# A change to a kernel

A Trainium2 kernel in Tile. Each change is traced through the code before it is run; then its result is given, and at the end why.

## The inputs

From the reference program:

~~~python
D_MODEL = 1024
BATCH = 1
SEQ = 128
DEPTH = 2
DEC_BATCH = 1
DEC_SEQ = 512
PAST_LEN = 128
GRID_W = 64
EPS = 1e-6
MLA_HEADS = 4
Q_LORA = 384
KV_LORA = 256
QK_NOPE = 128
QK_ROPE = 64
V_HEAD = 128
MLA_WIDTH = MLA_HEADS * V_HEAD
ROPE_BASE = 10000.0
Q_BLOCK = 128
LRU_WIDTH = 512
LRU_BLOCKS = 4
LRU_BLOCK = LRU_WIDTH // LRU_BLOCKS
CONV_W = 4
CONV_LEFT = 2
LRU_C = 8.0
IN_COLS = Q_LORA + KV_LORA + QK_ROPE + 2 * LRU_WIDTH
IN_SPLITS = (Q_LORA, Q_LORA + KV_LORA, Q_LORA + KV_LORA + QK_ROPE, Q_LORA + KV_LORA + QK_ROPE + LRU_WIDTH)
POOL_WINDOWS = (2, 4, 8, 16)
POOL_GROUP = D_MODEL // len(POOL_WINDOWS)
PEER_HEADS = 8
N_KEYS = 128
N_EXPERTS = N_KEYS * N_KEYS
PEER_DKEY = 256
PEER_TOPK = 16
PEER_CHUNK = 128
kernel_name = "hybrid_diffusion_mla_rglru_pool_peer_step"
~~~

The reference program's inputs, by name, type and shape:

~~~text
x_prompt: float32 [1, 128, 1024]
x_sample: float32 [1, 512, 1024]
cache_ckv_l0: float32 [1, 128, 256]
cache_krope_l0: float32 [1, 128, 64]
state_lru_l0: float32 [1, 2, 512]
c: float32 [1, 1024]
c_ctx: float32 [1024]
w_mod_l0: float32 [1024, 6144]
b_mod_l0: float32 [6144]
w_mod_l1: float32 [1024, 6144]
b_mod_l1: float32 [6144]
g_mix_l0: float32 [1024]
g_ffn_l0: float32 [1024]
g_mix_l1: float32 [1024]
g_ffn_l1: float32 [1024]
w_in_l0: float32 [1024, 1728]
g_q_l0: float32 [384]
w_uq_l0: float32 [384, 768]
g_kv_l0: float32 [256]
w_ukv_l0: float32 [256, 1024]
conv_w_l0: float32 [4, 512]
conv_b_l0: float32 [512]
w_rg_l0: float32 [2, 4, 128, 128]
b_rg_l0: float32 [2, 512]
w_ig_l0: float32 [2, 4, 128, 128]
b_ig_l0: float32 [2, 512]
lam_l0: float32 [2, 512]
w_o_l0: float32 [1024, 1024]
w_pool_l1: float32 [4, 256, 256]
s_pool_l1: float32 [1024]
peer_wq_l0: float32 [1024, 2048]
peer_keys_l0: float32 [8, 2, 128, 128]
peer_u_l0: float32 [16384, 1024]
peer_v_l0: float32 [16384, 1024]
peer_wq_l1: float32 [1024, 2048]
peer_keys_l1: float32 [8, 2, 128, 128]
peer_u_l1: float32 [16384, 1024]
peer_v_l1: float32 [16384, 1024]
g_final: float32 [1024]
~~~

## The kernel

This version passes the check below. Parts that the changes do not touch are left out, as marked.

~~~python
import math
import random
from contextlib import ExitStack
import numpy as np
import concourse.bass as bass
import concourse.tile as tile
from concourse import mybir
from concourse._compat import with_exitstack
F32 = mybir.dt.float32
F32R = mybir.dt.float32r
F16 = mybir.dt.float16
I32 = mybir.dt.int32
U32 = mybir.dt.uint32
AF = mybir.ActivationFunctionType
OP = mybir.AluOpType
AX = mybir.AxisListType
PSUM = bass.MemoryType.PSUM
DRAM = bass.MemoryType.DRAM
D = 1024
KD = D // 128
TP = 128
TS = 512
T = TP + TS
HT = T // 2
NB = 128
# ... lines 26 to 32 left out
GC = 16
NR = 8
V_ORDER = list(range(NB - NR, NB)) + list(range(NB - NR))
# ... lines 36 to 43 left out
class Plan:
# ... lines 45 to 52 left out
    def order(self, weight, shift, busy):
# ... lines 54 to 56 left out
        left, after = [0] * n, [[] for _ in range(n)]
# ... lines 58 to 63 left out
        idle, end, where, held, loaded = dict(busy), {}, {}, {}, None
        slots = {r: [0.0] * k for r, k in self.rings.items()}
        todo, out = [i for i in range(n) if not left[i]], []
        while todo:
            best = None
            for i in todo:
# ... lines 70 to 72 left out
                ring, only = take if isinstance(take, tuple) else (take, None)
                least = min(engines.values())
                for e, t in engines.items():
                    s = idle.get(e, 0.0)
# ... lines 77 to 89 left out
            _, i, e, s, t = best
            _, f, _, take, free, _, _, table = ops[i]
# ... lines 92 to 98 left out
            ring, only = take if isinstance(take, tuple) else (take, None)
# ... lines 100 to 111 left out
    def run(self, **busy):
# ... lines 113 to 115 left out
        for a in (0.0, 0.3, 0.3, 1.0):
            for w in (0.0, 0.01, 0.02, 0.05):
                shift = [a * rnd.random() for _ in range(n)]
                new = (*self.order(w, shift, busy), w, shift)
                best = min(best or new, new)
        for _ in range(400):
            shift = list(best[3])
            for _ in range(rnd.choice((1, 2, 4, 8, 16))):
# ... lines 124 to 127 left out
        for i, e in best[1]:
            self.ops[i][1](ENGINES.get(e))
ENGINES = {}
@with_exitstack
def tile_trunk(ctx: ExitStack, tc: tile.TileContext, a, o):
    nc = tc.nc
    V, G, S, PE, SP = nc.vector, nc.gpsimd, nc.scalar, nc.tensor, nc.sync
    ENGINES.update(V=V, G=G, S=S, PE=PE, SP=SP)
    pc = ctx.enter_context(tc.tile_pool(name="pc", bufs=1))
    pw = ctx.enter_context(tc.tile_pool(name="pw", bufs=1))
# ... lines 138 to 143 left out
    silu = pc.tile([128, 2, D], F32, name="silu")
# ... lines 145 to 150 left out
    def mod_chunks(l, pool, eng, order, bufs):
        for n in order:
            w = pool.tile([128, D], F32, name="wm", tag="wm", bufs=bufs)
            SP.dma_start(w, a[f"w_mod{l}"][n if l else n - 8])
            junk = pool.tile([128, D], F16, name="mjunk", tag="mjunk", bufs=1)
            for cc in range(2):
                eng.scalar_tensor_tensor(junk, w, 1.0, silu[:, cc], op0=OP.mult, op1=OP.mult,
                                         accum_out=mcol[:, l, n, cc:cc + 1])
                yield 1.15
    def mod_ops(plan, l, chunks, pool, tmp, late=0.0):
        done, loads = {}, []
        prev = []
        for n in chunks:
            w = {}
            def load(e, n=n, w=w):
                w[0] = tmp.tile([128, D], F32, name="wm", tag="wm", bufs=2)
# ... lines 167 to 171 left out
            for cc in range(2):
                pr = {}
                def mult(e, n=n, cc=cc, w=w, pr=pr):
                    if e is V:
                        junk = tmp.tile([128, D], F16, name="mjunk", tag="mjunk", bufs=1)
                        V.scalar_tensor_tensor(junk, w[0], 1.0, silu[:, cc], op0=OP.mult, op1=OP.mult,
                                               accum_out=mcol[:, l, n, cc:cc + 1])
                    else:
                        pr[0] = pool.tile([128, D], F32, name="mp", tag="mp", bufs=1)
# ... lines 181 to 189 left out
                ends.append(t)
            done[n] = ends
        return done
    def mod_finish(l, n0, n1):
        b = col(f"b_mod{l}")[:, n0:n1, None].to_broadcast([128, n1 - n0, 2])
        V.tensor_tensor(mcol[:, l, n0:n1], mcol[:, l, n0:n1], b, op=OP.add)
    def norm_cols(l, part):
        g = col(f"g_{'mix' if part == 0 else 'ffn'}{l}")[:, :, None].to_broadcast([128, KD, 2])
        sc = mcol[:, l, 24 * part + 8:24 * part + 16]
        V.scalar_tensor_tensor(sc, sc, 1.0, g, op0=OP.add, op1=OP.mult)
        return sc, mcol[:, l, 24 * part:24 * part + 8], mcol[:, l, 24 * part + 16:24 * part + 24]
    identf = pc.tile([128, 128], F32, name="identf")
    iota16 = pc.tile([128, 128], F16, name="iota16")
    ones = pc.tile([128, 128], F32, name="ones")
    perm = pc.tile([128, 128], F32, name="perm")
    eps = pc.tile([128, 1], F32, name="eps")
    warm = pc.tile([128, 1], F32, name="warm")
    G.iota(iota16, pattern=[[1, 128]], base=0, channel_multiplier=0,
           allow_small_or_imprecise_dtypes=True)
    G.memset(ones, 1.0)
    G.memset(eps, EPS)
    hh = pc.tile([128, KD, T], F32R, name="hh")
    hl = pc.tile([128, KD, T], F32R, name="hl")
    seq = []
    def add_seq(name, n, K, M, eng):
        for i in range(n) if isinstance(n, int) else n:
            seq.append((a[name][i], K, M, eng))
    add_seq("w_in", (0, 1, 2, 3, 8, 9, 10, 11, 12), 8, 128, "v")
    add_seq("w_kr", 1, 8, 128, "v")
    add_seq("w_in", (4, 5, 6, 7), 8, 128, "v")
    add_seq("w_uq", 6, 3, 128, "v")
    add_seq("w_uk", 4, 2, 128, "v")
    add_seq("w_uv", 1, 2, 512, "v")
    add_seq("w_o", 8, 8, 128, "g")
    for l in range(2):
# ... lines 225 to 233 stand in the diff
    st = {"load": 0, "split": 0, "get": 0}
    AHEAD = 3
    WB = 2
    def w_load():
        i = st["load"]
        if i < len(seq):
            ap, K, M, _ = seq[i]
            r = pw.tile([128, 1024], F32, name="wr", tag="wr", bufs=3)
            SP.dma_start(r[:, :K * M], ap if K == 1 else ap.rearrange("p k m -> p (k m)"))
            RAW[i] = r
            st["load"] += 1
    def w_hi():
        i = st["split"]
        while st["load"] <= i:
            w_load()
        _, K, M, eng = seq[i]
# ... lines 250 to 255 stand in the diff
        S.activation(hi[:, :n], RAW[i][:, :n], AF.Copy)
        SPLIT[i] = (hi, lo)
        st["split"] += 1
        return i
    def w_lo(i, eng=None):
        _, K, M, e = seq[i]
        n = K * M
        hi, lo = SPLIT[i]
        (eng or (V if e == "v" else G)).tensor_tensor(lo[:, :n], RAW.pop(i)[:, :n], hi[:, :n],
                                                      op=OP.subtract)
    def w_split():
        if st["split"] < len(seq):
            w_lo(w_hi())
    class Weights:
        def __init__(self, plan):
            self.plan, self.i, self.split = plan, st["get"], st["split"]
            self.last, self.uses, self.lo, self.arrive = [], {}, {}, {}
            self.ring = [i for i in range(self.i, self.split) if i not in EXTRA]
        def next(self):
            i, self.i = self.i, self.i + 1
            if i < self.split:
                return []
            deps = list(self.last)
            if i not in EXTRA:
                if len(self.ring) >= WB:
                    deps += self.uses.get(self.ring[-WB], [])
                self.ring.append(i)
            n = seq[i][1] * seq[i][2]
            if i in self.arrive:
                deps.append(self.arrive[i])
            elif i >= st["load"] and i - 3 in self.lo:
                deps.append(self.plan.add({"dma": 3.5}, lambda e: None, self.lo[i - 3]))
            h = self.plan.add({"S": 0.2 + n * 0.73e-3}, lambda e: w_hi(), *deps)
            self.last = [h]
            self.lo[i] = self.plan.add({"V": 0.1 + n * 1.04e-3, "G": 0.1 + n * 2.2e-3},
                                       lambda e: (w_lo(i, e), len(RAW) < 3 and w_load()), h)
            return [self.lo[i]]
        def used(self, *ops):
            self.uses[self.i - 1] = list(ops)
    def w_get(ahead=2):
        i = st["get"]
        st["get"] += 1
        while st["split"] < min(i + ahead, len(seq)):
            w_split()
        while st["load"] < min(i + 1 + AHEAD, len(seq)):
            w_load()
        _, K, M, _ = seq[i]
        hi, lo = SPLIT.pop(i)
        if K == 1:
            return hi, lo
        return (hi[:, :K * M].rearrange("p (k m) -> p k m", k=K),
                lo[:, :K * M].rearrange("p (k m) -> p k m", k=K))
# ... lines 308 to 326 left out
    class SumSq:
# ... lines 328 to 350 left out
        def mm(self, outs):
            while self.done < self.ready():
# ... lines 353 to 357 left out
    def rt_finish(pieces, width=D, recip=True):
# ... lines 359 to 368 left out
    def tsq(tmp):
        return lambda: tmp.tile([128, T], F32, name="sq", tag="t", bufs=4)
# ... lines 371 to 373 left out
    def sumsq(p_mm, tmp, src, K):
        ss, outs = ss_tile(p_mm)
        S.activation(warm, eps, AF.Sqrt)
        for k in range(K):
            sq = tmp.tile([128, T], F32, name="sq", tag="t", bufs=4)
# ... lines 379 to 382 left out
    def rstd2(tmp, ss, width):
        r = tmp.tile([128, T], F32, name="rt_", tag="rt", bufs=2)
# ... lines 385 to 389 left out
    def norm_ops(plan, tmp, A, B, rdy, cols_rdy, fine=0):
        out = {}
        for k in range(KD):
            t, xs, hs, ends = [], [], [], []
            for c0, c1 in ((0, HT), (HT, T)) if k < fine else ((0, T),):
                f = (c1 - c0) / T
                def scale(e, k=k, t=t, c0=c0, c1=c1):
                    if not t:
                        t.append(tmp.tile([128, T], F32, name="xn", tag="t", bufs=4))
# ... lines 399 to 412 left out
                def rest(e, k=k, t=t, c0=c0, c1=c1):
                    e.tensor_tensor(hl[:, k, c0:c1], t[0][:, c0:c1], hh[:, k, c0:c1], op=OP.subtract)
# ... lines 415 to 418 left out
                ends.append(plan.add(dve_pool(c1 - c0), rest, r))
# ... lines 420 to 423 left out
    def products(plan, p_mm, out, wts, RH, rdy, late, after):
# ... lines 425 to 427 left out
        for k in range(KD):
            for h, r in enumerate(rdy(k)):
                halves_ = (h,) if len(rdy(k)) == 2 else (0, 1)
                def f(e, k=k, halves_=halves_):
                    if not w:
                        w.extend(w_get(0))
# ... lines 434 to 460 left out
        V.tensor_scalar(s, z, 2.0, None, op0=OP.add)
        V.reciprocal(s, s)
        V.tensor_tensor(s, s, z, op=OP.mult)
        V.tensor_tensor(s2, s, s, op=OP.mult)
# ... lines 465 to 468 left out
        V.tensor_tensor(q, q, s, op=OP.mult)
        V.tensor_scalar(s, lam, -1.0, 0.0, op0=OP.mult, op1=OP.max)
        s8 = pc.tile([128, n], F32, name="s8")
        V.scalar_tensor_tensor(s8, q, 2.0, s, op0=OP.mult, op1=OP.add)
        V.tensor_scalar(s8, s8, -8.0, None, op0=OP.mult)
        return s8
    def mixer0(p_mm, tmp, gt, firsts):
        NK = TP + 128 + TS
# ... lines 477 to 479 left out
        RH = (halves(hh), halves(hl))
        with tc.tile_pool(name="pz", bufs=1) as pz:
            zc = pz.tile([128, 5, T], F32, name="zc", tag="zc", bufs=1)
            kv = pz.tile([128, 2, NK], F32, name="kv")
            kvf = tuple(t[:, 3:6].rearrange("p k t -> p (k t)")[:, :2 * NK]
                        .rearrange("p (k t) -> p k t", k=2) for t in (hh, hl))
            kvh, kvl = kvf
            with tc.tile_pool(name="pa", bufs=1) as pa:
# ... lines 488 to 490 left out
                cs = pa.tile([128, 2, TS], F32, name="cs")
# ... lines 492 to 494 left out
                with tc.tile_pool(name="plru", bufs=1) as pl:
                    UW = 2 + TP + 3 + TS + 1
# ... lines 497 to 503 left out
                    def project(K, t, deps=(), cut=None, late=1.0):
# ... lines 505 to 507 left out
                        for k0, k1 in ((0, cut), (cut, K)) if cut else ((0, K),):
                            def f(e, k0=k0, k1=k1):
                                if k0 == 0:
                                    r.append(p_mm.tile([128, 2, 512], F32, name="pp", tag="mm", bufs=3))
                                    r.append(w_get(0))
# ... lines 513 to 529 left out
                    for j in range(4):
# ... lines 531 to 535 left out
                        def pads(e, box=box):
                            box.append(pl.tile([128, UW], F32, name="uxp", tag="uxp", bufs=2))
                            for c0, c1 in ((0, 2), (2 + TP, 5 + TP), (5 + TP + TS, UW)):
                                G.memset(box[0][:, c0:c1], 0.0)
                        def inner(e, r=r, box=box):
                            evacuate(r, box[0][:, 2:2 + TP], box[0][:, 5 + TP:5 + TP + TS])
# ... lines 542 to 558 left out
                    def recurrence(d, jj, prev):
# ... lines 560 to 567 left out
                        for q in range(2):
                            j = 2 * jj + q
                            sg = []
                            for w, key, bn in ((0, "ga", "b_rg"), (1, "gi", "b_ig")):
                                r = []
                                def gate(e, w=w, j=j, r=r):
                                    r.append(p_mm.tile([128, 2, 512], F32, name="pg", tag="mm", bufs=3))
# ... lines 575 to 588 left out
                            def rest(e, q=q):
                                sq = tmp.tile([128, T], F32, name="lsq", tag="t", bufs=4)
                                V.tensor_tensor(sq, b["ga"][:, q], b["ga"][:, q], op=OP.mult)
                                V.scalar_tensor_tensor(b["th"][:, q], sq, 1.0, b["th"][:, q], op0=OP.add,
                                                       op1=OP.mult)
# ... lines 594 to 611 left out
                            rs = plan.add({"V": 1.5}, rest, de, take="t", free=(len(plan.ops),))
# ... lines 613 to 619 left out
                    def rms(src, deps, K, out):
                        sq, ss = [], []
                        def square(e, k):
                            sq.append(tmp.tile([128, T], F32, name="sq", tag="t", bufs=4))
# ... lines 624 to 632 left out
                        def root(e):
                            out.append(tmp.tile([128, T], F32, name="rt_", tag="rt", bufs=2))
# ... lines 635 to 644 left out
                    def rope(src, dst, dep, free=()):
# ... lines 646 to 649 left out
                        def turn(e):
                            t.append(tmp.tile([128, T], F32, name="rp", tag="t", bufs=4))
                            V.tensor_tensor(t[0][:, :TS], ps[0], cs[:, 1], op=OP.mult)
                            V.tensor_tensor(src(), src(), cs[:, 0], op=OP.mult)
                            V.tensor_tensor(dst(), src(), t[0][:, :TS], op=OP.add)
# ... lines 655 to 668 left out
                    def kr_out(e, r=r):
                        krt.append(tmp.tile([128, T], F32, name="kr", tag="t", bufs=4))
                        evacuate(r, krk[:, 0:TP], krt[0][:, :TS])
# ... lines 672 to 683 left out
                    rope(lambda: krt[0][:, :TS], lambda: krk[:, TP + 128:NK], krd, free=(krd,))
                    split = []
                    for j in range(3):
# ... lines 687 to 692 left out
                        split.append(plan.add(dve_pool(T), lambda e, j=j: e.tensor_tensor(
                            hl[:, j], cq[:, j], hh[:, j], op=OP.subtract), h))
                    kvn = []
                    for j in range(2):
# ... lines 697 to 703 left out
                        plan.add(dve_pool(NK), lambda e, j=j: e.tensor_tensor(
                            kvl[:, j], kv[:, j], kvh[:, j], op=OP.subtract), h)
                    plan.add({"SP": 0.1}, lambda e: SP.dma_start(o["ckv"], kv[:, :, 0:TP]), *kvn)
                    for j in (4, 5, 0, 1, 2, 3):
                        ops, r = project(3, 2.5, split)
# ... lines 709 to 722 left out
                    mod_ops(plan, 0, range(16, 24), None, tmp, 1.0)
# ... lines 724 to 727 left out
                with tc.tile_pool(name="pv_", bufs=1) as pvp, tc.tile_pool(name="ps", bufs=1) as pS:
# ... lines 729 to 735 left out
                    def key_product(j, r):
                        def f(e):
                            hi, lo = w_get(0)
                            r.append(p_mm.tile([128, 2, 512], F32, name="pk_", tag="mm", bufs=3))
                            mm3([r[0][:, h, :NK2] for h in range(2)], (wcol(hi), wcol(lo)),
# ... lines 741 to 751 left out
                    def value_product(c, r):
                        def f(e):
                            if not vw:
                                vw.append(w_get(0))
                            r.append(p_mm.tile([128, 512], F32, name="pv_", tag="s", bufs=2))
                            mm3(r, tuple((lambda k, t=t: t[:, k, c * 128:(c + 1) * 128]) for t in kvf),
                                tuple((lambda k, h, t=t: t[:, k, :]) for t in vw[0]), 2)
# ... lines 759 to 772 left out
                    for j in range(4):
                        h = plan.add({"S": 0.65}, lambda e, j=j: S.activation(hh[:, 4 + j], gug[:, j],
                                                                              AF.Copy), *ms, late=1.0)
                        gugs.append(plan.add(dve_pool(T), lambda e, j=j: e.tensor_tensor(
                            hl[:, 4 + j], gug[:, j], hh[:, 4 + j], op=OP.subtract), h, late=1.0))
# ... lines 778 to 781 left out
                    pts, pt0s = {}, tmp.tile([128, T], F32, name="pt0s", tag="rt", bufs=2)
# ... lines 783 to 804 left out
                    def expo(r):
                        def f(e):
                            r["p"] = p = tmp.tile([128, T], F32, name="p", tag="t", bufs=4)
# ... lines 808 to 824 left out
                    def put(h, qt, part, r):
                        def f(e):
                            if qt == 0:
                                return copy(pt0s[:, h * 128:(h + 1) * 128], [r[0][:, :128]])(e)
                            if h not in pts:
                                pts[h] = (pS.tile([128, 5, TS], F32, name="pt", tag="pt") if h % 2 else
# ... lines 831 to 838 left out
                    def attend(h, part, r):
                        def f(e):
# ... lines 841 to 845 left out
                            else:
                                pt = pts[h]
                                for c in range(5):
                                    PE.matmul(r[0], vv[:, 1 + c, hs_], pt[:, c, 0:TS],
# ... lines 850 to 852 left out
                    for h in range(4):
# ... lines 854 to 873 left out
                        for part, (t0, t1, c) in enumerate(TRUNKS):
# ... lines 875 to 882 left out
                            def rest(e, h=h, r=r, t0=t0, t1=t1):
                                V.tensor_tensor(hl[:, h, t0:t1], r[0][:, :t1 - t0], hh[:, h, t0:t1],
                                                op=OP.subtract)
                            hi = plan.add({"S": 0.7 * f}, rounded, at, *ms)
                            outs.append(plan.add({"V": 0.65 * f}, rest, hi, free=(at,)))
                    done = mod_ops(plan, 0, range(24, 48), pS, tmp)
                    gate = plan.add({"V": 0.1}, lambda e: mod_finish(0, 16, 24))
                    ssq = SumSq(KD, tsq(tmp))
                    ss = []
                    parts = []
                    def out_product(d, half, r):
                        def f(e):
                            if half == 0:
                                r["w"] = w_get(0)
# ... lines 897 to 933 left out
    def mixer1(p_mm, tmp, A, B, gt):
        with tc.tile_pool(name="pq", bufs=1) as pq:
            HW = 8 + TP + 8 + TS + 8
            P0, S0 = 8, 8 + TP + 8
            SPAN = ((P0, P0 + TP), (S0, S0 + TS))
            hp = pq.tile([128, KD, HW], F32, name="hp")
            for c0, c1 in ((0, 8), (P0 + TP, S0), (S0 + TS, HW)):
# ... lines 941 to 944 left out
            EDGE = ((P0, P0 + 8, 0), (P0 + TP - 8, S0 + 8, 8), (S0 + TS - 8, S0 + TS, 32))
# ... lines 946 to 964 left out
            def centre(k, cur, dt):
                def f(e):
                    for (t0, t1, c), (s0, s1) in zip(TRUNKS, SPAN):
                        V.scalar_tensor_tensor(dt[:, t0:t1], cur[:, s0:s1], 1.0 / WINDOWS[k // 2],
                                               hp[:, k, s0:s1], op0=OP.mult, op1=OP.subtract)
                return f
            def product(g, pst):
                def f(e):
                    hi, lo = w_get(0)
                    pst.append(p_mm.tile([128, 2, 512], F32, name="pl", tag="mm", bufs=3))
                    R = tuple((lambda k, h, t=t: t[:, 2 * g + k, h * HT:(h + 1) * HT])
                              for t in (hh, hl))
                    mm3([pst[0][:, h, :HT] for h in range(2)], (wcol(hi), wcol(lo)), R, 2)
                return f
            split, upds, last = {}, [], [plan.add({"S": 1.3}, lambda e: S.activation(warm, eps, AF.Sqrt))]
            nsum = [0]
            wts, chain = Weights(plan), []
            for k in (7, 6, 5, 4, 3, 2, 1, 0):
                g = k // 2
                xt = pq.tile([128, T], F32, name=f"xt{k}")
                sw = [pq.tile([128, HW], F32, name=f"sw{k}_{n}") for n in range(min(g + 1, 2))]
# ... lines 986 to 1001 left out
                split[k] = plan.add(dve_pool(T), tt(hl[:, k], xt, hh[:, k], OP.subtract), dep)
                tiles = {k: xt} if k % 2 else {**tiles, k: xt}
                if k % 2 == 0:
                    for d in (k, k + 1):
                        pst = []
                        dep = plan.add({"PE": 1.7}, product(g, pst), split[k], split[k + 1], *upds[-2:-1],
# ... lines 1008 to 1019 left out
                                          stop=(nsum[0] == KD - 1))
                            nsum[0] += 1
                        dep = plan.add({"S": 0.65}, square, dep, *last[:1], take="sq")
                        plan.add({"PE": 1.1}, total, dep, free=(dep,), late=0.5)
            for c in range(2):
                wts.next()
            plan.run()
            rt_finish([(ss[:, :, :HT], 0, T)], recip=False)
    def top16(v16, ix, s5, c, tt):
        sc = s5[:, tt]
        v, x = v16[:, tt, c], ix[:, tt, c]
        V.max(v[:, 0:8], sc)
        V.max_index(x[:, 0:8], v[:, 0:8], sc)
        V.match_replace(sc, v[:, 0:8], sc, -3e38)
        V.max(v[:, 8:16], sc)
        V.max_index(x[:, 8:16], v[:, 8:16], sc)
    def topk(pt, vt, xt, out):
        v16 = vt.rearrange("p (h s) k -> p h s k", h=NH)
        ixf = pt.tile([128, NH, 2, TK], F16, name="ixf")
        V.tensor_copy(ixf.rearrange("p h s k -> p (h s) k"), xt)
        cand = pt.tile([128, NH, 80], F32, name="cand")
        def bc(x, shape):
            return x.to_broadcast(shape)
        V.tensor_tensor(cand[:, :, 0:16], v16[:, :, 1], bc(v16[:, :, 0, 0:1], [128, NH, 16]), op=OP.add)
        V.tensor_tensor(cand[:, :, 16:72].rearrange("p h (i j) -> p h i j", i=7),
                        bc(v16[:, :, 0, 1:8, None], [128, NH, 7, 8]),
                        bc(v16[:, :, 1, None, 0:8], [128, NH, 7, 8]), op=OP.add)
        V.tensor_tensor(cand[:, :, 72:80], v16[:, :, 0, 8:16], bc(v16[:, :, 1, 0:1], [128, NH, 8]),
                        op=OP.add)
        yield 1.2
        fv = pt.tile([128, NH, TK], F32, name="fv")
        pos = pt.tile([128, NH, TK], U32, name="pos")
        for h in range(NH):
            sc = cand[:, h]
            V.max(fv[:, h, 0:8], sc)
            V.max_index(pos[:, h, 0:8], fv[:, h, 0:8], sc)
# ... lines 1056 to 1062 stand in the diff
        yield "block"
        S.activation(gv, gv, AF.Exp)
        posv = pos.rearrange("p h k -> p (h k)")
        p3 = pt.tile([128, 128], U32, name="p3")
        b7 = pt.tile([128, 128], U32, name="b7")
        f = pt.tile([128, 5, 128], F32, name="pf")
        ab = pt.tile([128, 2, 128], F16, name="ab")
        V.tensor_scalar(p3, posv, 3, None, op0=OP.logical_shift_right)
        V.tensor_scalar(b7, posv, 7, None, op0=OP.bitwise_and)
        V.tensor_copy(f[:, 0], posv)
        V.tensor_copy(f[:, 1], p3)
        V.tensor_copy(f[:, 2], b7)
        V.tensor_scalar(f[:, 3], f[:, 1], -1.0, 0.0, op0=OP.add, op1=OP.max)
        V.tensor_scalar(f[:, 4], f[:, 0], -72.0, 0.0, op0=OP.add, op1=OP.max)
        V.tensor_tensor(ab[:, 0], f[:, 3], f[:, 4], op=OP.add)
        V.scalar_tensor_tensor(f[:, 2], f[:, 0], 72.0, f[:, 2], op0=OP.is_lt, op1=OP.mult)
        V.tensor_scalar(f[:, 1], f[:, 1], 1.0, 8.0, op0=OP.is_equal, op1=OP.mult)
        V.tensor_tensor(ab[:, 1], f[:, 1], f[:, 2], op=OP.add)
        yield 2.4
        sm = pt.tile([128, NH], F32, name="gsum")
        V.tensor_reduce(sm, gv, axis=AX.X, op=OP.add)
        V.reciprocal(sm, sm)
        V.tensor_tensor(gv, gv, bc(sm[:, :, None], [128, NH, TK]), op=OP.mult)
        yield 0.7
        for s, dst in ((0, out["i"]), (1, out["j"])):
            eq = pt.tile([128, NH, TK, TK], F16, name="eq")
            V.tensor_tensor(eq.rearrange("p h k c -> p (h k) c"), bc(ab[:, s, :, None], [128, 128, TK]),
# ... lines 1090 to 1096 stand in the diff
        act_d = pd.tile([NB - NR, 128, TS], F32, name=f"act_d{l}")
        g_d = pd.tile([128, TS // GC, NB, GC], F32, name=f"g_d{l}")
        with tc.tile_pool(name="pg", bufs=1) as pg:
            hP = pg.tile([128, D], F32, name="hP")
            gP = pg.tile([128, 128], F32, name="gP")
# ... lines 1102 to 1107 stand in the diff
                    G.indirect_dma_start(out=r, out_offset=None,
                                         in_=a[f"u{l}" if s < 128 else f"v{l}"],
                                         in_offset=bass.IndirectOffsetOnAxis(
                                             ap=idx[:, s % 128:s % 128 + 1], axis=0))
                    gat[s] = r
            def act_tile():
                return pg.tile([128, TS], F32, name="at", tag="at", bufs=5)
            early, late = ExitStack(), ExitStack()
            pk = early.enter_context(tc.tile_pool(name="pkx", bufs=1))
            v16 = pk.tile([128, 5, 16, TK], F32, name="v16")
            ix = pk.tile([128, 5, 16, TK], U32, name="ix")
            with tc.tile_pool(name="ph", bufs=1) as tmp, \
                    tc.tile_pool(name="pmm", bufs=1, space=PSUM) as p_mm:
                keys = tmp.tile([128, 16, 128], F32, name="keys")
                SP.dma_start(keys, a[f"keys{l}"])
                RH = (halves(hh), halves(hl))
                qs = {}
                for n in range(2, 5):
                    EXTRA[st["get"] + n] = tuple(tmp.tile([128, 1024], F32R, name=f"wx{n}{m}")
                                                 for m in range(2))
                plan = Plan(t=4, s=2, mm=3)
                wts = Weights(plan)
                firsts = [[] for c in range(3)]
                hid = norm_ops(plan, tmp, A, B, reciprocals(plan), lambda k: (), 2)
                for k, (x, h, t, split) in hid.items():
                    pp = []
                    def turn(e, t=t, pp=pp):
                        pp.append(p_mm.tile([128, 512], F32, name="ptp", tag="s", bufs=2))
                        PE.transpose(pp[0][:, :128], t[0][:, 0:TP], identf)
                    def put(e, k=k, pp=pp):
                        out = hP[:, k * 128:(k + 1) * 128]
                        if e is S:
                            S.activation(out, pp[0][:, :128], AF.Copy)
                        else:
                            V.tensor_copy(out, pp[0][:, :128])
# ... lines 1143 to 1149 stand in the diff
                    q = qs[c]
                    pa = p_mm.tile([128, 512], F32, name="psa", tag="s", bufs=2)
                    for t in range(4 * part, 4 + part):
                        n = (t % 4) * 128
                        PE.matmul(pa[:, n:n + 128], q[:, t * 128:(t + 1) * 128], keys[:, c], start=True,
                                  stop=True)
                    return pa
                def score_copy(s5, part, pa):
                    if part:
                        S.activation(s5[:, 4], pa[:, :128], AF.Copy)
                    else:
                        S.activation(s5[:, 0:4], pa.rearrange("p (t n) -> p t n", t=4), AF.Copy)
                def s5_tile():
                    return tmp.tile([128, 5, 128], F32, name="s5", tag="s5", bufs=3)
                begun = []
                for c in range(3):
                    last, begun = products(plan, p_mm, firsts[c], wts, RH, lambda k: hid[k][3], 0.4 * c,
                                           begun)
                    if c == 2:
                        break
                    s5 = []
                    def copied(e, c=c):
                        qs[c] = copy_q(firsts[c][0])
                    qd = plan.add({"S": 0.65}, copied, last)
                    for part in range(2):
                        pa = []
                        def scored(e, c=c, part=part, s5=s5, pa=pa):
                            if not s5:
                                s5.append(s5_tile())
                            pa.append(score_mm(c, s5[0], part))
                        sd = plan.add({"PE": 0.22 if part else 0.87}, scored, qd, take="s")
                        qd = plan.add({"S": 0.2 if part else 0.5},
                                      lambda e, part=part, s5=s5, pa=pa: score_copy(s5[0], part, pa[0]),
                                      sd, free=(sd,))
                        for t in range(4) if part == 0 else (4,):
                            plan.add({"V": 1.6}, lambda e, c=c, t=t, s5=s5: top16(v16, ix, s5[0], c, t), qd)
# ... lines 1186 to 1194 left out
                for c in range(2, 16):
                    if c == 2:
                        ps = firsts[c][0]
                    else:
                        hi, lo = w_get()
                        ps = p_mm.tile([128, 2, 512], F32, name="pp", tag="mm", bufs=3)
                        mm3([ps[:, h, :HT] for h in range(2)], (wcol(hi), wcol(lo)), RH, KD)
# ... lines 1202 to 1205 left out
            pps = late.enter_context(tc.tile_pool(name="pps", bufs=1, space=PSUM))
# ... lines 1207 to 1224 left out
            def evac_group(g):
                ohs, _, sg, ch, pgm = g
                t4 = ohs[0][1] % GC
                S.activation(sg[:, :, t4:t4 + 4], pgm.rearrange("p q i -> p i q"), AF.Copy,
                             scale=1.0 / GSCALE)
                if t4 == GC - 4:
# ... lines 1231 to 1237 left out
            def background():
                for tt in range(5):
# ... lines 1240 to 1242 left out
                    yield from topk(pu, v16[:, tt], ix[:, tt], {"i": fi, "j": fj, "g": fg})
                    if tt == 0:
                        V.scalar_tensor_tensor(idx, fi, 128.0, fj, op0=OP.mult, op1=OP.add)
                        yield "block"
                        fetch(0)
                        fetch(1)
                        yield "prompt"
                        continue
                    pp = bank("pt_")
                    yield "block"
                    for n, src in enumerate((fi, fj, fg)):
                        PE.transpose(pp[:, n * 128:(n + 1) * 128], src, identf)
                    yield "block"
# ... lines 1256 to 1261 left out
                    V.scalar_tensor_tensor(gs[:, 1], pp[:, 256:384], GSCALE, gs[:, 0],
                                           op0=OP.mult, op1=OP.subtract)
                    V.tensor_scalar(gs[:, 2], gs[:, 0], 1e-30, None, op0=OP.max)
                    V.reciprocal(gs[:, 2], gs[:, 2])
                    V.tensor_tensor(gs[:, 1], gs[:, 1], gs[:, 2], op=OP.mult)
                    yield 2.2
                    ohs = []
                    for tl in range(128):
                        if tl % GC == 0:
                            stag = pu.tile([128, NB, GC], F32, name="stag", tag="stag", bufs=2)
                        oh = pu.tile([128, 3, 128], F16, name="oh", tag="oh", bufs=24)
                        V.tensor_scalar(oh[:, 0], iota16, ij[:, 1, tl:tl + 1], None,
                                        op0=OP.is_equal)
                        V.tensor_scalar(oh[:, 1], iota16, ij[:, 0, tl:tl + 1],
                                        gs[:, 0, tl:tl + 1], op0=OP.is_equal, op1=OP.mult)
                        ohs.append((oh, tl))
                        if tl % 4 == 3:
                            stages[0].append([ohs, gs[:, 1], stag, ((tt - 1) * 128 + tl) // GC])
                            ohs = []
                            yield "grp"
            bg = background()
            credit = -10.0
            ndot = [0, False]
            alive = True
            opened = []
            vorder = V_ORDER
            def open_late():
                pv = late.enter_context(tc.tile_pool(name="pv", bufs=1))
                opened.append(pv)
                opened.append(pv.tile([128, NR, TS], F32, name="ares"))
                opened.append(pv.tile([128, D], F32, name="accP"))
                opened.append(mod_chunks(1, pv, V, range(48), 2) if l == 0 else iter(()))
            gts = {}
            ats = {}
            ws = {}
            def load_g(n, q0, q1):
# ... lines 1298 to 1304 stand in the diff
            def load_a(n):
                if n >= NB:
                    return
                i = vorder[n]
                if i >= NB - NR:
                    ats[n] = opened[1][:, i - (NB - NR)]
                else:
                    ats[n] = act_tile()
# ... lines 1313 to 1319 stand in the diff
                V.tensor_tensor(w32.rearrange("p (c t) -> p c t", t=GC),
                                at.rearrange("p (c t) -> p c t", t=GC),
                                gts[n // 8][:, :, n % 8, :], op=OP.mult)
# ... lines 1323 to 1332 stand in the diff
                    tuple((lambda k, h, t=t: t[:, k, TP:T]) for t in (hh, hl)), KD)
                e = drain(2, evac_group)
                m = drain(1, mm_group)
                if i < NB - NR:
                    at = act_tile()
                    S.activation(at, ps, AF.Gelu_apprx_tanh)
                    S.dma_start(act_d[i], at)
                else:
                    assert opened
                    S.activation(opened[1][:, i - (NB - NR)], ps, AF.Gelu_apprx_tanh)
                stages[2] += m
                stages[1] += g
                if not alive and not any(stages) and not opened:
# ... lines 1346 to 1355 stand in the diff
                            fetch(ndot[0] + 2)
                            dot(ndot[0])
                            ndot[0] += 1
                            credit -= 1.2
                while credit > 0 and alive:
                    cst = next(bg, None)
                    if cst is None:
                        alive = False
                    elif cst == "prompt":
                        ndot[1] = True
                    elif cst == "block":
                        break
                    elif cst == "grp":
                        credit -= 1.6
                        ngrp += 1
                        if ngrp == 2:
                            break
                    else:
                        credit -= cst
                if opened:
                    next(opened[3], None)
                    if i - t_open < 8:
# ... lines 1378 to 1384 stand in the diff
            V.tensor_tensor(aP, aP, gP, op=OP.mult)
            def axpy(s):
                vg = gat.pop(128 + s)
                if s == 0:
                    V.tensor_scalar(accP, vg, aP[:, 0:1], None, op0=OP.mult)
                else:
                    V.scalar_tensor_tensor(accP, vg, aP[:, s:s + 1], accP, op0=OP.mult,
                                           op1=OP.add)
            po = [bank("po") for d in range(KD)]
            s_ax = [0]
# ... lines 1395 to 1404 stand in the diff
                for p, (x, y) in enumerate(PAIRS):
                    for d in range(KD):
                        PE.matmul(po[d], (hi, lo)[x][:, d * 128:(d + 1) * 128], (wh, wl)[y],
                                  start=(n == 0 and p == 0), stop=False)
                for _ in range(2 if n % 16 == 15 else 1):
                    if s_ax[0] < 128:
# ... lines 1411 to 1416 stand in the diff
                pass
            assert s_ax[0] == 128
            ssS = SumSq(KD, act_tile, TP, T, tail=4)
            tr = []
            for d in range(KD):
                for p, (x, y) in enumerate(PAIRS):
                    PE.matmul(po[d], (hi, lo)[x][:, d * 128:(d + 1) * 128], (wh, wl)[y],
                              start=False, stop=(p == 2))
                if d in (2, 3):
                    pp = bank("pt2")
                    for q in range(4):
                        e = 4 * (d - 2) + q
                        PE.transpose(pp[:, q * 128:(q + 1) * 128], accP[:, e * 128:(e + 1) * 128],
                                     identf)
                    tr.append(pp)
                V.scalar_tensor_tensor(xT[:, d, TP:T], po[d], gt[:, d, 1:2], xT[:, d, TP:T],
                                       op0=OP.mult, op1=OP.add)
                ssS.add(xT[:, d, TP:T])
                if d in (3, 4, 5, 6):
                    for e in (2 * d - 6, 2 * d - 5):
                        V.scalar_tensor_tensor(xT[:, e, 0:TP], tr[e // 4][:, e % 4 * 128:e % 4 * 128 + 128],
                                               gt[:, e, 0:1], xT[:, e, 0:TP], op0=OP.mult, op1=OP.add)
            pS, pP = bank("ssS"), bank("ssP")
            sqP = pg.tile([128, KD, 128], F32, name="sqP", tag="gat", bufs=4)
            S.activation(sqP, xT[:, :, 0:TP], AF.Square)
            V.tensor_reduce(rt[:, 0:TP], sqP.rearrange("p k t -> p t k"), axis=AX.X, op=OP.add)
            ssS.mm([(pS, TP, T)])
            PE.matmul(pP[:, :TP], ones, rt[:, 0:TP], start=True, stop=True)
            rt_finish([(pP[:, :TP], 0, TP), (pS, TP, T)], recip=False)
            late.close()
    with tc.tile_pool(name="tmp", bufs=1) as tmp, tc.tile_pool(name="pmm", bufs=1, space=PSUM) as p_mm:
        with tc.tile_pool(name="pm0", bufs=1) as pm0:
            gb, bb = col("g_mix0"), pm0.tile([128, KD], F32, name="bb")
            A, B, gt = mcol[:, 0, 8:16], mcol[:, 0, 0:8], mcol[:, 0, 16:24]
            plan = Plan(t=4, s=2, sq=4, mp=2, wmn=6, wm=6)
# ... lines 1452 to 1457 left out
            def load_row(cc):
                crow.append(pm0.tile([1, D], F32, name="crow", tag="mp", bufs=2))
# ... lines 1460 to 1462 left out
            def fetch_mod(dst, done, name, ring):
                n = len(done)
                def load():
                    dst.append(pm0.tile([128, D], F32, name=ring, tag=ring, bufs=6))
# ... lines 1467 to 1479 left out
            wts.arrive = {st["get"] + n: d for n, d in enumerate(wd)}
            EXTRA[st["get"] + 2] = tuple(tmp.tile([128, 1024], F32R, name="wm", tag="wm", bufs=2)
# ... lines 1482 to 1519 left out
            rd = plan.add({"S": 0.7}, lambda e: S.activation(v2(rt), ss[:, :, :HT], AF.Sqrt, bias=eps,
                                                             scale=1.0 / D), *prev, warmed)
# ... lines 1522 to 1524 left out
            for n in range(8):
# ... lines 1526 to 1550 left out
                for cc in range(2):
                    pr = []
                    def mult(e, n=n, cc=cc, pr=pr):
                        if e is V:
                            junk = pm0.tile([128, D], F16, name="mjunk", tag="mjunk", bufs=1)
                            V.scalar_tensor_tensor(junk, scale_w[n], 1.0, silu[:, cc], op0=OP.mult,
                                                   op1=OP.mult, accum_out=mcol[:, 0, n + 8, cc:cc + 1])
                        else:
                            pr.append(pm0.tile([128, D], F32, name="mp", tag="mp", bufs=2))
# ... lines 1560 to 1570 left out
            hid = norm_ops(plan, tmp, A, B, rds, lambda k: cold[k])
            for k, (x, h, t, split) in hid.items():
                plan.add({None: 0.0}, lambda e: None, *split, free=(x,))
            RH = (halves(hh), halves(hl))
# ... lines 1575 to 1581 left out
        mixer0(p_mm, tmp, gt, firsts)
# ... lines 1583 to 1586 left out
    with tc.tile_pool(name="tmp", bufs=1) as tmp, tc.tile_pool(name="pmm", bufs=1, space=PSUM) as p_mm:
        mixer1(p_mm, tmp, A, B, gt)
    A, B, gt = norm_cols(1, 1)
    peer(1, A, B, gt)
    with tc.tile_pool(name="tmp", bufs=1) as tmp, tc.tile_pool(name="pmm", bufs=1, space=PSUM) as p_mm:
        plan = Plan()
        rdy = reciprocals(plan)
        for k in range(KD):
            for h in range(2):
                y = []
                def product(e, y=y, k=k, c0=h * HT, c1=h * HT + HT):
                    y.append(tmp.tile([128, HT], F32, name="y", tag="y", bufs=16))
# ... lines 1599 to 1614 left out
def _layout(inp):
# ... lines 1616 to 1634 left out
    t = np.arange(TS)
# ... lines 1636 to 1642 left out
    for g, w in enumerate(WINDOWS):
        for n, (s0, s1) in ((TP, (0, 8)), (TS, (24, 32))):
# ... lines 1645 to 1649 left out
    for l in range(2):
        wm = np.ascontiguousarray(f[f"w_mod_l{l}"].T).reshape(48, 128, D)
        a[f"w_mod{l}"] = wm if l else wm[8:]
    a["w_modn"] = _chunks(f["w_mod_l0"][:, :D], KD).reshape(KD, 128, D)
# ... lines 1654 to 1673 left out
    for l in range(2):
# ... lines 1675 to 1677 left out
        a[f"uT{l}"] = np.ascontiguousarray(f[f"peer_u_l{l}"].reshape(NB, 128, KD, 128)
# ... lines 1679 to 1682 left out
def kernel(**inputs):
# ... lines 1684 to 1698 left out
    y = g["yT"].transpose(1, 0, 2).reshape(D, T).T
# ... lines 1700 to 1704 left out
~~~

## The check

Each version is built for the chip and then run in the instruction-level simulator with its race detector on. The run must end, and the outputs must be finite and agree with the reference within bounds. A version can fail by a data race, a semaphore race, a deadlock, NaN or inf, wrong values, a read of memory that it has not written, or a refusal by the build. The simulator fills memory that was never written with NaN and refuses most reads of bytes that still belong to an earlier tile. Tile gives a tile its slot at its first write; tiles of one tag take their slots in the order in which the code first writes them, while other ready work may be reordered; a deadlock over slots is found when the kernel is built.

## Change 1, to the kernel above

~~~diff
--- before.py
+++ after.py
@@ -225,9 +225,9 @@
         if l == 1:
             add_seq("w_pool", 8, 2, 128, "v")
         add_seq(f"w_q{l}", 16, 8, 128, "g")
-        add_seq(f"uT{l}", NB, 8, 128, "g")
+        add_seq(f"uT{l}", NB, 8, 128, "v")
         for i in V_ORDER:
-            seq.append((a[f"v{l}"][i * 128:(i + 1) * 128], 1, D, "g"))
+            seq.append((a[f"v{l}"][i * 128:(i + 1) * 128], 1, D, "v"))
     RAW = {}
     SPLIT = {}
     EXTRA = {}
@@ -250,6 +250,8 @@
         n = K * M
         if i in EXTRA:
             hi, lo = EXTRA.pop(i)
+            if callable(hi):
+                hi, lo = hi(), lo()
         else:
             hi = pw.tile([128, 1024], F32R, name="wh", tag="wh", bufs=WB)
             lo = pw.tile([128, 1024], F32R, name="wl", tag="wl", bufs=WB)
@@ -1056,7 +1058,7 @@
             V.match_replace(sc, fv[:, h, 0:8], sc, -3e38)
             V.max(fv[:, h, 8:16], sc)
             V.max_index(pos[:, h, 8:16], fv[:, h, 8:16], sc)
-            yield 0.8
+            yield 1.55
         gm = out["g"]
         gv = gm.rearrange("p (h k) -> p h k", h=NH)
         V.tensor_tensor(gv, fv, bc(fv[:, :, 0:1], [128, NH, TK]), op=OP.subtract)
@@ -1090,7 +1092,7 @@
                             bc(iota16[:, None, 0:TK], [128, 128, TK]), op=OP.is_equal)
             yield 2.2
             V.tensor_tensor(eq, eq, bc(ixf[:, :, s, None, :], [128, NH, TK, TK]), op=OP.mult)
-            yield 2.2
+            yield 1.2
             V.tensor_reduce(dst, eq.rearrange("p h k c -> p (h k) c"), axis=AX.X, op=OP.add)
             yield 2.2
     def peer(l, A, B, gt):
@@ -1102,6 +1104,9 @@
             aP = pg.tile([128, 128], F32, name="aP")
             idx = pg.tile([128, 128], I32, name="idx")
             gat = {}
+            for i in range(st["get"] + 18, st["get"] + 16 + 2 * NB, 3):
+                EXTRA[i] = tuple((lambda n=n: pg.tile([128, 1024], F32R, name=n, tag=n, bufs=1))
+                                 for n in ("wh3", "wl3"))
             def fetch(s):
                 if s < 256 and s not in gat:
                     r = pg.tile([128, D], F32, name="gat", tag="gat", bufs=4)
@@ -1143,7 +1148,7 @@
                     tr = plan.add({"PE": 0.15}, turn, h[0], take="s", late=0.5)
                     plan.add({"S": 0.25, "V": 0.25}, put, tr, *split, free=(tr, x), late=0.3)
                 def copy_q(ps):
-                    q = tmp.tile([128, T], F32, name="q", tag="q", bufs=4)
+                    q = tmp.tile([128, T], F32, name="q", tag="q", bufs=2)
                     S.activation(v2(q), ps[:, :, :HT], AF.Copy)
                     return q
                 def score_mm(c, s5, part):
@@ -1298,7 +1303,12 @@
                 if n >= NB // 8:
                     return
                 if q0 == 0:
-                    gts[n] = opened[0].tile([128, TS // GC, 8, GC], F32, name="gt_", tag="gt_", bufs=2)
+                    if n % 2:
+                        gts[n] = hl.rearrange("p k t -> p (k t)")[:, :8 * TS].bitcast(F32).rearrange(
+                            "p (c i t) -> p c i t", c=TS // GC, i=8)
+                    else:
+                        gts[n] = opened[0].tile([128, TS // GC, 8, GC], F32, name="gt_", tag="gt_",
+                                                bufs=1)
                 i = vorder[8 * n]
                 c0, c1 = q0 * (TS // GC) // 8, q1 * (TS // GC) // 8
                 SP.dma_start(gts[n][:, c0:c1], g_d[:, c0:c1, i:i + 8, :])
@@ -1313,7 +1323,7 @@
                     SP.dma_start(ats[n], act_d[i])
             def make_w(n):
                 if n >= NB:
-                    return
+                    return lambda: None
                 pv = opened[0]
                 at = ats.pop(n)
                 w32 = pv.tile([128, TS], F32, name="w32", tag="w32", bufs=2)
@@ -1323,10 +1333,10 @@
                 wh = pv.tile([128, TS], F32R, name="wgh", tag="wgh", bufs=2)
                 wl = pv.tile([128, TS], F32R, name="wgl", tag="wgl", bufs=2)
                 S.activation(wh, w32, AF.Copy)
-                V.tensor_tensor(wl, w32, wh, op=OP.subtract)
                 ws[n] = (wh, wl)
+                return lambda: V.tensor_tensor(wl, w32, wh, op=OP.subtract)
             for i in range(NB):
-                hi, lo = w_get()
+                hi, lo = w_get(3)
                 g = drain(0, a2_group)
                 ps = bank("pu_")
                 mm3([ps], (wcol(hi), wcol(lo)),
@@ -1346,10 +1356,10 @@
                     early.close()
                     open_late()
                     t_open = i
-                credit = min(credit + 5.0, 8.0)
+                credit = min(credit + 4.6, 6.0)
                 ngrp = 0
                 if ndot[1]:
-                    for _ in range(1 if alive or i % 2 else 2):
+                    for _ in range(1 if alive else 2):
                         if ndot[0] < 128:
                             fetch(ndot[0])
                             fetch(ndot[0] + 1)
@@ -1378,7 +1388,7 @@
                         load_g(0, i - t_open, i - t_open + 1)
                 if i == NB - 2:
                     load_a(0)
-                    make_w(0)
+                    make_w(0)()
             assert ndot[0] == 128
             pv, _, accP, mods = opened
             S.activation(aP, aP, AF.Gelu_apprx_tanh)
@@ -1395,10 +1405,15 @@
             for n in range(1, 4):
                 load_a(n)
             for n in range(NB):
-                hi, lo = w_get()
+                hi, lo = w_get(1)
                 load_a(n + 4)
                 load_g(n // 8 + 1, n % 8, n % 8 + 1)
-                make_w(n + 1)
+                ahead = []
+                while st["split"] < min(st["get"] + 2, st["get"] + NB - n, len(seq)):
+                    ahead.append(w_hi())
+                rest = make_w(n + 1)
+                for i in ahead:
+                    w_lo(i)
                 wh, wl = ws.pop(n)
                 if n == NB - 1:
                     break
@@ -1411,6 +1426,7 @@
                         axpy(s_ax[0])
                         s_ax[0] += 1
                         fetch(128 + s_ax[0] + 1)
+                rest()
                 if n % 8 < 5:
                     next(mods, None)
             for _ in mods:
~~~

### Trace

**Step 1, the hunks in order.**
- `add_seq(f"uT{l}"...)` and the `v{l}` entries: the low-part subtraction moves from G to V.
- `w_hi`: an EXTRA entry may be a pair of callables, called at split time.
- `topk`: yield costs 0.8→1.55 (eight times) and 2.2→1.2 (twice).
- `peer`: every third weight from `get+18` goes to tags `wh3`/`wl3` in `pg`, bufs=1, 4 KiB each.
- `copy_q`: tag `q` bufs 4→2.
- `load_g`: odd `gts` live in `hl`; tag `gt_` bufs 2→1.
- `make_w`: returns the `wl` subtraction as a closure.
- U loop: `w_get(3)`; credit 4.6 with cap 6; one dot while alive, two after; `make_w(0)()`.
- V loop: `w_get(1)`, explicit `w_hi` ahead, `w_lo` after `make_w`, `rest()` at the end.

**Step 2, subtraction on V.** `w_lo` picks `V if e == "v" else G`. Operands are F32 and F32R in SBUF, the same shapes already used for `w_in`. Legal.

**Step 3, callable EXTRA.** `hi, lo = hi(), lo()` evaluates both lambdas before rebinding. The lambdas bind `n=n`, and `pg` is open throughout the loops. The `wx` and `wm` entries are tiles and take the old branch. With b = `get` at peer entry, the keys are b+18, 21, ..., b+270; q uses b..b+15, U b+16..b+143, V b+144..b+271. The `wx` keys b+2..b+4 do not clash.

**Step 4, does any split need a slot whose reader is not yet issued?** The last q call, `w_get()` at b+15, splits b+16.
- U i=0 (b+16): splits 17 and 18. 17 takes the `wh` slot of 15, whose products are issued; 18 takes a fresh `wh3`.
- i=1: splits 19, takes 16's slot; its products came in i=0.
- i=2: splits 20, takes 17's.
- i=3: splits 21 into `wh3`, held by 18, used in i=2.

Splitting j+2 while getting j always reuses j-1. Middle trip b+80: 82 is in the ring (82-18=64), its holders are 79 and 80, and it takes 79's. Closed by `mm3` coming after `w_get(3)` in each trip.

**Step 5, V loop.** U's last trip split through b+145 and loaded through b+146. At n=0, `w_get(1)` splits nothing and loads 147 into the `wr` slot of 144, already split. Then `get`=b+145, so `w_hi` does 146, taking 143's slot, whose products are past. n=1 splits 147 into the `wh3` of 144, read by n=0's matmuls. At n=126 the bound is min(b+273, b+271+2), so 272 is split into 269's slot, used at n=125. At n=127 the bound is b+273: nothing. Weight 271 stays held for the final `d` loop. The state left is get=272, split=273, exactly what `w_get()` with ahead 2 left before, so `Weights` in `mixer1` starts with the same ring. In layer 1 `len(seq)` bounds it. Each `w_hi` has its `w_lo(i)` in the same trip before the tile is used.

**Step 6, deferred `wl`.** Is `wl` of n+1 written before use? `rest()` runs at the end of trip n, and `ws.pop(n + 1)` is used in trip n+1. At n=126 `rest()` writes number 127; at n=127 `make_w(128)` returns a no-op and the break skips it harmlessly. Number 0 is written by `make_w(0)()`. Tags `w32`, `wgh`, `wgl` hold two: number n+2 is first written after number n's matmuls are issued.

**Step 7, `gts` in `hl`.** `hl` has 8·640 = 5120 words; the view takes 4096 = 32·8·16. F32R and F32 are the same width. The first write is `load_g(1, 0, 1)` at V n=0, after the last U product reading `hl` was issued; the write-after-read is on one tracked tile, so Tile orders it. gts[1] is filled over n=0..7 and read by `make_w(8)` at n=7, whose `load_g` call precedes it in that trip. Its last read is `make_w(15)` at n=14; gts[3] begins at n=16. gts[2] uses the single `gt_` slot from n=8; gts[0] was last read at n=6. Does anybody need the old `hl` later? The axpy path reads `gat`, and `norm_ops` and `mixer1` rewrite `hl[:, k]` before their products. Nothing reads stale F32 bytes.

**Step 8, tag `q`.** c=0 and 1 are copied and scored inside the plan. For c≥2 the printed part shows products; the copy and score lines are left out, so the lag is not visible. With a lag of one, two slots suffice.

**Step 9, asserts driven by credit.** Are 128 dots done and is `opened` set by i=119? By hand:
- i=0,1 negative; i=2: 3.8 pays 1.2, 1.55, 1.55; i=3, 4 finish the eight; i=5 block; i=6..8 run the rest to the `idx` block; i=9 prompt. Dots start at i=10.
- tt=1: the eight done at i=11, block i=12, the rest to i=16, blocks at i=16 and 17, groups from i=18 two per trip: 32 groups to i=33, where credit settles at 4.8-3.2=1.6.
- tt=2: i=34..42, groups i=43..58. Period 25: tt=3 groups 68..83, tt=4 groups 93..108. The generator ends at i=109.

Dots: 100 by i=109, the other 28 in fourteen trips, done at i=123. Lines 1256 to 1261 are left out; one more block per tt would give i=113 and completion at i=125. Both satisfy `assert ndot[0] == 128`. Opening follows once the stages drain, a few trips later, before i=120, where `assert opened` is first met. The eight `load_g(0, ...)` pieces need opening by i=119, as does `make_w(0)` at i=126. Margin remains.

**Step 10, space.** `pg` grows 8192 bytes. In `ph`, `q` gives back 2·2560=5120, net +3072; in `pv`, `gt_` gives back 16384, net -8192; beside the `pu` tiles the full 8192 is added. Totals cannot be formed: tiles of `pc` and `pu` are left out. The Trainium skill's SBUF page gives about 208 KiB usable per partition. The printed tiles of the U phase suggest roughly 200 KiB, so this remains a risk without a printed contradiction.

**Step 11, weighing.** No printed line yields a race, a stale read or a slot cycle. The riskiest new access is the DMA of `g_d` into `hl`, closed by `load_g(1, ...)` coming after all U products and by the last read of gts[1] at n=14 before n=16. What is left is a space refusal or the unseen `q` lag. The forecast is a pass.

Verdict before the run: it passes the check (chance of passing: 80 in 100).

### Result

The version passed the check. It also gave the right result on a Trainium2 chip.

## Why change 1 passed

A near version deadlocked:

~~~text
DeadlockException: Deadlock detected!
Tile wh_19282 (needed by I-19284, InstActivation from kernel.py::258) is waiting for a slot of tag 'wh' (without tag= or offset=, a tile's tag is its name) of pool 'pw' (bufs=2); all of that tag's slots are held by wh_19210, wh_19246.
Tile pt2_19302 (needed by I-19303, InstMatmult from kernel.py::1445) is waiting for a slot of tag 'b' of pool 'pps' (bufs=8); all of that tag's slots are held by po_13505, po_13506, po_13507, po_13508, po_13509, po_13510, po_13511, po_13512.
If the tiles on a line above must be live at the same time, raise bufs= for their tag or give some of them another tag.
  line 1711, in kernel: with tile.TileContext(nc) as tc:
~~~

From that version to this one:

~~~diff
--- before.py
+++ after.py
@@ -1410,5 +1410,5 @@
                 load_g(n // 8 + 1, n % 8, n % 8 + 1)
                 ahead = []
-                while st["split"] < min(st["get"] + 2, len(seq)):
+                while st["split"] < min(st["get"] + 2, st["get"] + NB - n, len(seq)):
                     ahead.append(w_hi())
                 rest = make_w(n + 1)
~~~

The delicate place is the last V trip of layer 0. With b the weight index at `peer` entry, `w_get(1)` at n=127 takes b+271 and leaves `get`=b+272, `split`=b+273. Without the added term the bound is b+274, so `w_hi` asks for a `wh` slot for b+273. The keys in `EXTRA` end at b+270, so b+273 is in the two-slot ring, held by b+271 and b+272. That matches `wh_19210, wh_19246`, though the message does not say which weights these are.

The slot of b+271 frees only after the matmuls of the closing `for d in range(KD)` loop. There the transposes need a `pt2` bank at d=2, while eight `po` tiles hold all eight `b` slots. A `po` bank frees after V's `scalar_tensor_tensor` into `xT`. On V, the `w_lo` of b+273 comes earlier and needs the blocked activation's `hi`. The cycle is activation, `w_lo`, `po` evacuation, `pt2`, the remaining matmuls, activation. The message names the two slot waits; the V link is likely, read from the code.

`st["get"] + NB - n` makes the bound b+273 at n=127, so nothing is split before `break`. In layer 1 `len(seq)` already stops it. The rule comes from the code's slot counts, this cycle and the message: no tile may be requested ahead of the work that frees its slot when that work waits for the request or for something queued behind it.

The trace in hindsight. The forecast was right. Step 5 decided it: "At n=127 the bound is b+273: nothing", together with b+271 "held for the final `d` loop". It did not follow what one more split would do through V and the `po` banks, and step 11 named the `g_d` load into `hl` as riskiest instead. Step 8 rested on left-out lines, step 9 partly so, and the "roughly 200 KiB" of step 10 was a guess, not a sum. The pass settles those doubts: the space fits, two `q` slots suffice, and the credit schedule meets the asserts.

To carry over. When a change splits weights further ahead, recount the last trip: a prefetch issued before the final consumers must not need the slot those consumers still hold when its second half sits, ahead of the evacuations, on the engine that frees PSUM banks those consumers need.
